# A change to a kernel

A Trainium2 kernel in raw Bass. Each change is traced through the code before it is run; then its result is given, and at the end why.

## The inputs

From the reference program:

~~~python
D_MODEL = 1024
BATCH = 1
SEQ = 256
DEPTH = 2
HEAD_DIM = 64
GROUP_HEADS = 4
GROUP_WIDTH = GROUP_HEADS * HEAD_DIM
N_GROUPS = 4
MIX_WIDTH = N_GROUPS * GROUP_WIDTH
ROPE_THETA = 10000.0
EPS = 1e-6
Q_BLOCK = 128
NEG = -1e30
MLA_Q_RANK = 192
MLA_KV_RANK = 128
MLA_NOPE = 64
MLA_ROPE = 32
MLA_V = 64
MLA_QK = MLA_NOPE + MLA_ROPE
SWA_KV_HEADS = 2
WINDOW = 128
MOBA_BLOCK = 256
MOBA_TOPK = 3
D_FF = 2816
CONV_WIDTH = 3
PLE_DIM = 256
SB_COLS = 3 * GROUP_WIDTH
MLA_COLS = MLA_Q_RANK + MLA_KV_RANK + MLA_ROPE
SWA_COLS = GROUP_WIDTH + 2 * SWA_KV_HEADS * HEAD_DIM
MOBA_COLS = 3 * GROUP_WIDTH
OFF_SB = 0
OFF_MLA = OFF_SB + SB_COLS
OFF_SWA = OFF_MLA + MLA_COLS
OFF_MOBA = OFF_SWA + SWA_COLS
N_IN = OFF_MOBA + MOBA_COLS
kernel_name = 'hybrid_parallel_head_groups_block'
_drawn_inputs = setup_inputs
def setup_inputs(seed: int = 0) -> dict:
    key = jax.random.key(seed)
    ks = jax.random.split(key, 32)
    f32 = jnp.float32
    def nrm(k, shape, fan_in):
        return jax.random.normal(k, shape, f32) * (fan_in ** -0.5)
    def gain(k, shape):
        return 1.0 + 0.05 * jax.random.normal(k, shape, f32)
    L = DEPTH
    return {
        'x': jax.random.normal(ks[0], (BATCH, SEQ, D_MODEL), f32),
        'p': jax.random.normal(ks[1], (DEPTH, BATCH, SEQ, PLE_DIM), f32),
        'positions': jnp.tile(jnp.arange(SEQ, dtype=jnp.int32)[None, :], (BATCH, 1)),
        'attn_norm': gain(ks[2], (L, D_MODEL)),
        'w_in': nrm(ks[3], (L, D_MODEL, N_IN), D_MODEL),
        'mla_q_norm': gain(ks[4], (L, MLA_Q_RANK)),
        'mla_w_uq': nrm(ks[5], (L, MLA_Q_RANK, GROUP_HEADS * MLA_QK), MLA_Q_RANK),
        'mla_kv_norm': gain(ks[6], (L, MLA_KV_RANK)),
        'mla_w_ukv': nrm(ks[7], (L, MLA_KV_RANK, GROUP_HEADS * (MLA_NOPE + MLA_V)), MLA_KV_RANK),
        'mla_q_gain': gain(ks[8], (L, MLA_QK)),
        'mla_k_gain': gain(ks[9], (L, MLA_QK)),
        'swa_q_gain': gain(ks[10], (L, HEAD_DIM)),
        'swa_k_gain': gain(ks[11], (L, HEAD_DIM)),
        'swa_sinks': 0.5 * jax.random.normal(ks[12], (L, GROUP_HEADS), f32),
        'moba_q_gain': gain(ks[13], (L, HEAD_DIM)),
        'moba_k_gain': gain(ks[14], (L, HEAD_DIM)),
        'group_norm': gain(ks[15], (L, MIX_WIDTH)),
        'w_o': nrm(ks[16], (L, MIX_WIDTH, D_MODEL), MIX_WIDTH * 2 * DEPTH),
        'ffn_norm': gain(ks[17], (L, D_MODEL)),
        'w_up': nrm(ks[18], (L, D_MODEL, 2 * D_FF), D_MODEL),
        'conv_w': nrm(ks[19], (L, CONV_WIDTH, 2 * D_FF), CONV_WIDTH),
        'conv_b': 0.01 * jax.random.normal(ks[20], (L, 2 * D_FF), f32),
        'w_down': nrm(ks[21], (L, D_FF, D_MODEL), D_FF * 2 * DEPTH),
        'ple_proj': nrm(ks[22], (L, PLE_DIM, D_MODEL), PLE_DIM * 2 * DEPTH),
        'ple_gate': nrm(ks[23], (L, D_MODEL, D_MODEL), D_MODEL),
    }
def setup_inputs(seed=0):
    import zlib
    import numpy as np
    out = dict(_drawn_inputs(seed))
    spreads = {}
    factors = {'mla_q_norm': 4.667,
     'mla_q_gain': 4.278,
     'mla_k_gain': 4.526,
     'swa_q_gain': 4.066,
     'swa_k_gain': 4.485,
     'swa_sinks': 64.0,
     'moba_q_gain': 4.8,
     'moba_k_gain': 4.567,
     'conv_b': 8.0}
    for name, (base, spread) in spreads.items():
        noise = np.random.default_rng([zlib.crc32(name.encode()), seed]).standard_normal(out[name].shape)
        drawn = base * np.exp(spread * noise) if base else spread * noise
        out[name] = __import__('jax').numpy.asarray(drawn.astype(out[name].dtype))
    for name, factor in factors.items():
        out[name] = (out[name] * factor).astype(out[name].dtype)
    return out
~~~

## The kernel

This version passes the check below. Parts that the changes do not touch are left out, as marked.

~~~python
from contextlib import ExitStack
import numpy as np
import concourse.bass as bass
from concourse import mybir
F32 = mybir.dt.float32
F32R = mybir.dt.float32r
BF16 = mybir.dt.bfloat16
I32 = mybir.dt.int32
ALU = mybir.AluOpType
ACT = mybir.ActivationFunctionType
AX = mybir.AxisListType
P = 128
D = 1024
SEQ = 256
DEPTH = 2
TT = SEQ // P
KT = D // P
H = 4
HD = 64
GW = H * HD
# ... lines 21 to 23 left out
QR, KVR = 192, 128
NOPE, PE_DIM = 64, 32
# ... lines 26 to 34 left out
G_FFN, G_GROUP = 0, D
# ... lines 36 to 38 left out
S_KVN = S_QN + QR
S_SINK = S_KVN + KVR
S_ALL = S_SINK + H
S_ROW = -(-S_ALL // 16) * 16
RING = 3
DEEP = 6
(M_MLA_A, M_MLA_B, M_SB_Q, M_SB_K, M_SB_V, M_MOBA_A, M_MOBA_B, M_SWA_A, M_SWA_B, M_MOBA_V
 ) = range(10)
WIN_PARTS = [(OFF_MLA, MLA_COLS, 0, KT // 2), (OFF_MLA, MLA_COLS, KT // 2, KT // 2),
# ... lines 48 to 52 left out
WO_ROWS = [(0, 2), (2, 2), (6, 1), (7, 1), (4, 2)]
GATE_ROWS = [(0, 2), (2, 2), (4, 2), (6, 1), (7, 1)]
U_WO = len(WIN_PARTS)
U_PROJ = U_WO + len(WO_ROWS)
# ... lines 57 to 67 left out
U_GATE = U_DOWN + STEPS
# ... lines 69 to 73 left out
SLOT = 2048
UP_AT = 32
COLS = ([n * w for _, w, _, n in WIN_PARTS] + [n * D for _, n in WO_ROWS]
# ... lines 77 to 83 left out
ST_L = _cols(8)
# ... lines 85 to 88 left out
RS_MLA, RS_MOBA, RS_SWA = _cols(8), _cols(8), _cols(8)
# ... lines 90 to 92 left out
DENS = [_cols(8) for _ in range(3)]
RDEN = _cols(8)
ST_G = _cols(16)
ST_ALL = _at[0]
GROUP_ORDER = [SB, MLA, MOBA, SWA]
PER_LAYER = {
    "x_squared": 8, "roots": 12, "hn_ready": 4, "xT_ready": 12, "hT_ready": 4, "roots_wide": 1, "row_root": 1,
    "xT_high": 12, "xT_low": 12, "pr_ready": 6, "squared": 7, "sums_ready": 4, "ssk_ready": 1,
    "lat_done": 2, "lat_T": 2, "cT_ready": 2, "mla_up": 2, "mla_up_ready": 4, "v_ready": 6,
# ... lines 102 to 109 stand in the diff
    "proj_done": 3, "pp_ready": 4, "down_done": 3, "x_mlp": 4, "gate_ready": 3, "sigmoid": 4, "ple_term": 4,
    "x_done": 4, "tables": 1, "sg_landed": 16, "uq_landed": 16, "uq2_landed": 16,
    "ukv_landed": 16, "conv_landed": 16, "p_landed": 16, "ng_landed": 16,
}
PAIRED = (0, 2, 1, 3)
GROUPED = (0, 1, 2, 3)
EVEN_ODD = ((slice(0, HD), slice(0, H, 2)), (slice(HD, P), slice(1, H, 2)))
LOW_HIGH = ((slice(0, HD), slice(0, 2)), (slice(HD, P), slice(2, H)))
PART_BANKS = (5, 4, 6)
PART_COLS = (slice(512, 1024), slice(0, 512), slice(1024, 1536))
PARTS = 3
# ... lines 121 to 127 left out
def build(nc, x_in, p_cols, positions, w_in, w_uq, w_ukv, attn_cols, norm_gains,
          small_gains, w_o, w_up, conv_cols, w_down, ple_proj, ple_gate, out):
    with ExitStack() as ctx:
# ... lines 131 to 134 left out
        with nc.sbuf_tensor("raw", [P, DEEP, SLOT], F32) as raw:
            pass
        wl = sb("wl", [P, DEEP, SLOT], F32R)
# ... lines 138 to 148 left out
        above = sb("above", [P, P], BF16)
# ... lines 150 to 152 left out
        with nc.sbuf_tensor("proj_h", [P, SLOT], F32R) as proj_h:
            pass
        hT = sb("hT", [P, KT, SEQ])
        hT_hl = sb("hT_hl", [P, KT * 2 * SEQ + UP_AT], F32R)
# ... lines 157 to 162 left out
        with nc.sbuf_tensor("g_late", [P, 2, STEPS - EARLY, 2, SEQ], F32R) as g_late:
            pass
        hn = sb("hn", [P, TT, D])
        lat = sb("lat", [P, 1280])
        with nc.sbuf_tensor("mT_r", [P, 2 * H * SEQ], F32R) as mT_r:
            pass
        mT = sb("mT", [P, 2, H, SEQ])
        v_moba = sb("v_moba", [P, TT, GW])
        v_swa = sb("v_swa", [P, TT, 2 * HD])
        v_sb = sb("v_sb", [P, TT, GW])
# ... lines 173 to 175 left out
        with nc.sbuf_tensor("pT_l", [P, 2, SEQ], F32R) as pT_l:
            pass
        pT = sb("pT", [P, 2, SEQ])
        pT_h = sb("pT_h", [P, 2, SEQ], F32R)
        ng = sb("ng", [P, 2 * D])
        with nc.sbuf_tensor("uq_l", [P, 2, H * QK], F32R) as uq_l:
            pass
        uq = sb("uq", [P, 2, H * QK])
        with nc.sbuf_tensor("ukv_l", [P, H * 2 * HD], F32R) as ukv_l:
# ... lines 185 to 191 left out
        with nc.sbuf_tensor("pb_r", [P, 1536], F32R) as pb_r:
            pass
        pb = sb("pb", [P, 1536])
        with nc.sbuf_tensor("pt_r", [P, 1536], F32R) as pt_r:
            pass
        pt = sb("pt", [P, 1536])
# ... lines 198 to 200 left out
        ident = sb("ident", [P, P])
# ... lines 202 to 209 left out
        ps = ctx.enter_context(nc.psum_tensor("ps", [P, 8, 512], F32))
        mk = hT[:].rearrange("p k n -> p (k n)")[:, 0:TT * H * QK].rearrange(
            "p (t h n) -> p t h n", t=TT, h=H)
        mq = lat[:, 0:768].rearrange("p (t h n) -> p t h n", t=TT, h=H)
# ... lines 214 to 219 stand in the diff
        def w_high(u):
            a = UP_AT if U_FFN <= u < U_DOWN else 0
            return wh[u % RING][:, a:a + SLOT]
        hT_all, hU_all = (hT_hl[:, a:a + KT * 2 * SEQ].rearrange("p (k a n) -> p k a n", k=KT, a=2)
# ... lines 224 to 237 left out
        raw_landed = [sem(f"raw_landed{n}") for n in range(DEEP)]
        h_made = sem("h_made")
        l_made = sem("l_made")
# ... lines 241 to 251 left out
        F = {name: sem(name) for name in PER_LAYER}
# ... lines 253 to 265 left out
        def stat(a, n=1):
            return st[:, a:a + n]
# ... lines 268 to 271 left out
        def highs(layer, u):
            return layer * (UNITS - len(WHOLE)) + u + 1 - len(WHOLE) if u >= U_FFN else (
                layer * (UNITS - len(WHOLE)) + HIGHS[u + 1])
# ... lines 275 to 279 left out
        def _(sp):
            for t in range(TT):
                sp.dma_start(x[:, t, :], x_in[0, t * P:(t + 1) * P, :]).then_inc(x_landed[t], 16)
            for layer in range(DEPTH):
                base = before(layer)
                def load(src, u):
                    slot, k = u % DEEP, src.shape[1]
                    if layer or u >= DEEP:
                        sp.wait_ge(w_used, layer * UNITS + u - DEEP + 1 + RING)
# ... lines 289 to 318 left out
        def _(pool):
# ... lines 320 to 322 left out
            for j in range(HD // 2):
                freq = float(np.float32(ROPE_THETA ** (-2.0 * j / HD)))
                last = pool.memset(inv_freq[:, j:j + 1], freq)
# ... lines 326 to 345 left out
            for layer in range(DEPTH):
                base = before(layer)
                def low(u, done=ffn_l_made):
                    slot, n = u % DEEP, COLS[u]
                    pool.wait_ge(h_made, highs(layer, u))
                    pool.tensor_tensor(wl[:, slot, 0:n], raw[:, slot, 0:n],
                                       w_high(u)[:, 0:n].bitcast(F32), ALU.subtract
                                       ).then_inc(done, 1)
# ... lines 354 to 387 left out
                def make_tables():
                    for i, c in enumerate((S_SWAQ, S_SWAK, S_MOBAQ, S_MOBAK)):
                        def gain(a, n):
                            return sg[:, a:a + n].unsqueeze(1).broadcast_to([P, TT, n])
                        for o, table, g in (
# ... lines 393 to 395 left out
                            last = pool.tensor_tensor(o, table, g, ALU.mult)
# ... lines 397 to 427 left out
        def _(act):
# ... lines 429 to 433 left out
            for layer in range(DEPTH):
                base = before(layer)
                def high(u, halves=False):
                    slot, n, c = u % DEEP, COLS[u], 0
                    act.wait_ge(raw_landed[slot],
                                (layer * (UNITS // DEEP) + u // DEEP + 1) * 16)
                    last = u - RING
                    while last in WHOLE:
                        last -= RING
                    act.wait_ge(w_used, layer * UNITS + last + 1 + RING)
# ... lines 444 to 447 left out
                    act.activation(w_high(u)[:, c:n], raw[:, slot, c:n], ACT.Copy
                                   ).then_inc(h_made, 1)
                def x_high(n, banks, quarters=range(4)):
                    for k in quarters:
                        t, half = divmod(k, 2)
                        c = slice(4 * half, 4 * half + 4), slice(t * P, (t + 1) * P)
                        if n == 0:
                            act.wait_ge(F["hT_ready"], base["hT_ready"] + k + 1)
                            src = hT[:, c[0], c[1]]
                        else:
                            act.wait_ge(F["xT_ready"], base["xT_ready"] + n + k + 1)
                            src = ps[:, banks[k], :].rearrange("p (k n) -> p k n", k=4)
                        act.activation((hU_h if n == 4 else hT_h)[:, c[0], c[1]], src, ACT.Copy
                                       ).then_inc(F["xT_high"], 1)
                def latent_high(a, unit, layer, name):
                    n = COLS[unit]
                    act.wait_ge(raw_landed[unit], (layer * (UNITS // DEEP) + 1) * 16)
                    act.activation(a[:, 0:n], raw[:, unit, 0:n], ACT.Copy).then_inc(F[name], 1)
                def copied(dst, src, ready, n, done, **kw):
                    if ready == "unit":
                        unit_done(act, layer, n)
                    else:
                        act.wait_ge(F[ready], base[ready] + n)
                    act.activation(dst, src, ACT.Copy, **kw).then_inc(F[done], 1)
# ... lines 472 to 478 left out
                def exps(g, rs, den, order=PAIRED, parts=range(PARTS)):
                    if g:
                        act.wait_ge(F["probs_T"], base["probs_T"] + PARTS * g)
                    else:
                        act.wait_ge(F["pv_ready"], base["pv_ready"] + 1)
                    for part in parts:
                        act.wait_ge(F["softmax_bias"], base["softmax_bias"] + PARTS * g + part + 1)
                        cols = range(ST_ALL)[part_heads(order, part)]
                        w = PART_COLS[part]
                        w = (w.stop - w.start) // len(cols)
                        for i, col in enumerate(cols):
                            c = PART_COLS[part].start + i * w
                            act.activation(pb[:, c:c + w],
                                           ps[:, PART_BANKS[part], i * w:(i + 1) * w], ACT.Exp,
# ... lines 493 to 503 stand in the diff
                    return lat[:, 768 + t * GW:768 + (t + 1) * GW]
                def group_mix(n):
                    g = GROUP_ORDER[n]
                    copied(mixed(True, g),
# ... lines 508 to 532 left out
                act.dma_start(pT[:], p_cols[layer]).then_inc(F["p_landed"], 16)
# ... lines 534 to 566 left out
                act.activation(rot[:, :, 0:H * QK], mq.rearrange("p t h n -> p t (h n)"),
                               ACT.Square).then_inc(F["squared"], 1)
                for t in range(TT):
                    act.activation(
                        tmp[:, t * 256:(t + 1) * 256].rearrange("p (h n) -> p h n", h=H),
                        mkv[:, t, :, 0:NOPE], ACT.Square).then_inc(F["squared"], 1)
# ... lines 573 to 576 left out
                for b in range(3):
                    c = slice(b * 512, (b + 1) * 512)
                    act.wait_ge(F["sb_z"], base["sb_z"] + b + 1)
                    act.activation(sb_e[:, c], ps[:, 4 + b, :], ACT.Abs).then_inc(F["sb_abs"], 1)
                for b in range(3):
                    c = slice(b * 512, (b + 1) * 512)
                    act.wait_ge(F["sb_abs"], base["sb_abs"] + b + 1)
                    act.activation(sb_e[:, c], sb_e[:, c], ACT.Exp, scale=-1.0
                                   ).then_inc(F["sb_exp"], 1)
                for b in range(3):
                    c = slice(b * 512, (b + 1) * 512)
                    act.wait_ge(F["sb_exp"], base["sb_exp"] + b + 1)
# ... lines 589 to 594 left out
                act.activation(rot[:], pr[:, 1], ACT.Square).then_inc(F["squared"], 1)
# ... lines 596 to 615 left out
                for t in range(TT):
                    rooted(pr[:, 1, t, 0:384], ps[:, SWA_BANKS[t], 0:384], t, "unit", M_SWA_B,
                           "pr_ready")
                    act.activation(v_swa[:, t, :], ps[:, SWA_BANKS[t], 384:512], ACT.Identity,
                                   scale=stat(ST_X + 6 + t)).then_inc(F["v_ready"], 1)
# ... lines 621 to 638 left out
                for t in range(TT):
                    for rows, heads in LOW_HIGH:
                        copied(qk_swa[rows, heads, t * P:(t + 1) * P],
                               ps[rows, 2 + t, 0:256].rearrange("p (k n) -> p k n", k=2),
                               "swa_T", 1 + t, "swaT_ready")
                    copied(qk_swa[:, H, t * P:(t + 1) * P], ps[:, 2 + t, 256:384],
                           "swa_T", 1 + t, "swaT_ready")
# ... lines 646 to 651 stand in the diff
                            (layer * (UNITS // DEEP) + U_PROJ // DEEP + 1) * 16)
                act.activation(proj_h[:], raw[:, U_PROJ % DEEP, :], ACT.Copy
                               ).then_inc(F["proj_high"], 1)
                high(13)
                group_squares(2)
                exps(2, RS_SWA, DENS[2], GROUPED)
# ... lines 658 to 663 stand in the diff
                high(U_FFN)
                def pp_out(n):
                    copied(pp[n], ps[:, PROJ_BANKS[n], :], *(
# ... lines 667 to 677 left out
                def low_half(s, half):
                    bank = 4 * (1 - s % 2) + 2 * half
                    unit_done(act, layer, unit_up(s, half))
                    act.activation(low_halves[half], ps[:, bank:bank + 2, SEQ:2 * SEQ], ACT.Copy
                                   ).then_inc(F["low_copied"], 1)
                def taps(s, half):
                    par, bank = s % 2, 4 * (1 - s % 2) + 2 * half
# ... lines 685 to 735 left out
        def _(pe):
            pe.sem_inc(w_used, RING)
            pe.wait_ge(consts_made, 12)
            for layer in range(DEPTH):
# ... lines 740 to 775 left out
                def project_T(u, bank, columns=range(2), blocks=range(KT), halves=False):
                    slot, high = (u % DEEP, w_high(u)) if halves else unit(u)
# ... lines 778 to 799 left out
                def wide(u, n, k0, act_h, act_l, first, last, name=None):
                    slot, high = unit(u)
# ... lines 802 to 813 left out
                def scores(g, q, k):
# ... lines 815 to 822 left out
                    def tile_1(heads, bank):
                        for i, h in enumerate(heads):
                            o = ps[:, bank, i * 256:(i + 1) * 256]
                            pe.matmul(o, q(h)[:, P:SEQ], k(h)[:, 0:SEQ], start=(i == 0),
# ... lines 827 to 829 left out
                        return mm
                    tile_0(PAIRED[0:2])
# ... lines 832 to 842 stand in the diff
                                pe.matmul(o[:, 0:P], ident_b[:], prev_mask[:], start=(i == 0),
                                          stop=False, skip_group_check=True)
# ... lines 845 to 850 stand in the diff
                                         start=False, stop=True, skip_group_check=True)
                    def tile_1(i):
                        h, j = order[i], i % 2
                        return pe.matmul(ps[:, 5 + i // 2, j * 256:(j + 1) * 256],
                                         q(h)[:, P:SEQ], k(h)[:, 0:SEQ], start=False, stop=True,
                                         skip_group_check=True)
                    tile_0(2)
                    tile_1(0)
                    tile_0(3).then_inc(F["upper_rows"], 1)
                    tile_1(1).then_inc(F["scores_ready"], 1)
                    tile_1(2)
                    pe.wait_ge(F["upper_rows"], base["upper_rows"] + g + 1)
# ... lines 863 to 892 stand in the diff
                    name = "xT_low" if lows else "xT_high"
                    pe.wait_ge(F[name], base[name] + 2 * t + 2)
# ... lines 895 to 994 left out
                sb_keys(1, 0).then_inc(F["sb_z"], 1)
# ... lines 996 to 998 left out
                sb_keys(3, 0).then_inc(F["sb_z"], 1)
                sb_keys(1, 1).then_inc(F["sb_z"], 1)
# ... lines 1001 to 1033 left out
                          skip_group_check=True).then_inc(F["sb_minus"], 1)
                pe.wait_ge(F["mT_ready"], base["mT_ready"] + 2)
                mla_T(1)
# ... lines 1037 to 1052 stand in the diff
                    pe.wait_ge(F["group_done"], base["group_done"] + n + 1)
                    for k in range(2):
                        for t in range(TT):
                            mm = pe.transpose(
                                ps[:, 7, k * 256 + t * P:k * 256 + (t + 1) * P],
                                hn[:, t, g * GW + k * P:g * GW + (k + 1) * P], ident[:])
                    mm.then_inc(F["groups_T"], 1)
                def project_out(n, banks=range(4)):
                    k0, m = WO_ROWS[n]
                    act_h, act_l = mixed(True, k0 // 2), mixed(False, k0 // 2)
                    last = n == len(WO_ROWS) - 1
                    slot, high = unit(U_WO + n)
                    for b in banks:
                        t, half = divmod(b, 2)
                        cols = [slice(k * D + half * 512, k * D + half * 512 + 512)
                                for k in range(m)]
                        tok = slice(t * P, (t + 1) * P)
                        if last and b == 0:
                            for k, c in enumerate(cols):
                                pe.matmul(ps[:, b, :], act_h[:, k0 % 2 + k, tok], high[:, c],
                                          start=False, stop=False, skip_group_check=True)
                                pe.matmul(ps[:, b, :], act_h[:, k0 % 2 + k, tok], wl[:, slot, c],
                                          start=False, stop=False, skip_group_check=True)
                            pe.wait_ge(F["mix_low"], base["mix_low"] + 4)
                            for k, c in enumerate(cols):
                                mm = pe.matmul(ps[:, b, :], act_l[:, k0 % 2 + k, tok], high[:, c],
                                               start=False, stop=k == m - 1,
                                               skip_group_check=True)
                        else:
                            for k, c in enumerate(cols):
                                mm = split_product(ps[:, b, :], act_h[:, k0 % 2 + k, tok],
                                                   act_l[:, k0 % 2 + k, tok], high[:, c],
                                                   wl[:, slot, c], n == 0 and k == 0,
                                                   last and k == m - 1)
                        if last and b < 3:
                            mm.then_inc(F["wo_done"], 1)
                    if b == 3:
# ... lines 1090 to 1095 stand in the diff
                        mm = pe.transpose(ps[:, t, j * P:(j + 1) * P], rot[:, t, j * P:(j + 1) * P],
                                          ident[:])
                    mm.then_inc(F["moba_T"], 1)
                pe.wait_ge(F["pr_ready"], base["pr_ready"] + 6)
                pe.wait_ge(F["v_ready"], base["v_ready"] + 4)
                project_tile(M_MOBA_V, 0, (2, 3), 0)
                group_T(0)
# ... lines 1103 to 1110 stand in the diff
                    for j in range(3):
# ... lines 1112 to 1140 stand in the diff
                def project_p(n):
                    slot, _ = unit(U_PROJ)
                    t, half = divmod(n, 2)
                    for k in range(2):
                        c = slice(k * D + half * 512, k * D + half * 512 + 512)
                        tok = slice(t * P, (t + 1) * P)
                        mm = split_product(ps[:, PROJ_BANKS[n], :], pT_h[:, k, tok],
# ... lines 1148 to 1155 left out
                pe.wait_ge(F["proj_low"], base["proj_low"] + 2)
# ... lines 1157 to 1162 left out
                def up(s, half):
                    slot, high = unit(unit_up(s, half))
                    if half == 0 and s > 1:
                        pe.wait_ge(F["conv_done"], base["conv_done"] + (s - 1) * 4)
                    for j in range(2):
# ... lines 1168 to 1170 left out
                        bank = 4 * (1 - s % 2) + 2 * half + j
# ... lines 1172 to 1204 left out
                slot, high = unit(U_GATE)
# ... lines 1206 to 1249 left out
        def _(dve):
            tt, stt, ts = dve.tensor_tensor, dve.scalar_tensor_tensor, dve.tensor_scalar
# ... lines 1252 to 1280 left out
            def rope_tables():
# ... lines 1282 to 1284 left out
                for a in range(2):
                    dve.tensor_copy(rope_c32[:, :, a * 16:(a + 1) * 16], rope_c[:, :, 0:32:2])
                    last = dve.tensor_copy(rope_s32[:, :, a * 16:(a + 1) * 16],
                                           rope_s[:, :, a * 32:(a + 1) * 32:2])
                last.then_inc(rope_done, 1)
# ... lines 1290 to 1299 left out
            for layer in range(DEPTH):
# ... lines 1301 to 1308 left out
                def x_low(n, banks, quarters=range(4)):
                    for k in quarters:
# ... lines 1311 to 1313 left out
                        src = hT[o] if n == 0 else ps[:, banks[k], :].rearrange(
# ... lines 1315 to 1318 left out
                def latent_low(o, a, unit, n, high, low):
                    dve.wait_ge(F[high], n)
                    c = slice(0, COLS[unit])
                    tt(o[:, c], raw[:, unit, c], a[:, c].bitcast(F32), ALU.subtract
                       ).then_inc(F[low], 1)
                def rotate(i, c, n):
# ... lines 1325 to 1327 left out
                    src, r, o = view(pr[:, 1]), view(rot), view(tmp2)
                    last = tt(r, src, gc[:, i].unsqueeze(2).broadcast_to([P, TT, n, HD]), ALU.mult)
                    for a in range(2):
                        last = tt(o[:, :, :, a * w:(a + 1) * w],
# ... lines 1332 to 1335 left out
                def rotated(kh, name):
                    if kh == H:
                        tt(rot[:], rot[:], tmp2, ALU.add).then_inc(F[name], 1)
                        return
                    for t in range(TT):
                        order = [ap[:, t, 0:GW].rearrange("p (a b n) -> p b a n", a=2, b=2)
# ... lines 1342 to 1347 left out
                def low(u, halves=False):
                    slot, n, c = u % DEEP, COLS[u], 0
                    if halves:
                        c = n // 2
                        dve.wait_ge(F["sbq_high"], base["sbq_high"] + 1)
                        tt(wl[:, slot, 0:c], raw[:, slot, 0:c], w_high(u)[:, 0:c].bitcast(F32),
                           ALU.subtract).then_inc(F["sbq_low"], 1)
# ... lines 1355 to 1360 stand in the diff
                    tt(mixed(False, g), ps[:, 7, :].rearrange("p (k n) -> p k n", k=2),
                       mixed(True, g).bitcast(F32), ALU.subtract).then_inc(F["mix_low"], 1)
# ... lines 1363 to 1377 left out
                def row_max(g, rs, order=PAIRED, sinks=None):
                    if g:
                        dve.wait_ge(F["probs_ready"], base["probs_ready"] + 8 * g)
                    for part in range(PARTS):
                        heads = part_heads(order, part)
                        def col(a):
                            return st[:, a + heads.start:a + heads.stop:heads.step or 1]
                        n = len(range(ST_ALL)[heads])
                        dve.wait_ge(F["scores_ready"], base["scores_ready"] + PARTS * g + part + 1)
                        chained(dve.tensor_reduce(
                            col(MX), ps[:, PART_BANKS[part], :].rearrange("p (h n) -> p h n", h=n),
                            AX.X, ALU.max))
                        if sinks is None:
                            stt(col(NB), col(MX), -1.0, col(rs), ALU.mult, ALU.mult
                                ).then_inc(F["softmax_bias"], 1)
                            continue
                        h0 = heads.start % H
                        sink = sg[:, sinks + h0:sinks + h0 + n]
                        chained(tt(col(MX), col(MX), col(rs), ALU.mult))
                        chained(tt(col(MX), col(MX), sink, ALU.max))
                        ts(col(NB), col(MX), -1.0, None, ALU.mult
# ... lines 1399 to 1418 stand in the diff
                def group_norm(n):
# ... lines 1420 to 1428 stand in the diff
                    for k in range(4):
                        turned(layer, k)
                    x_low(0, AT_START)
                    latent_low(wl[:, M_MLA_B], pt_r, M_MLA_B, 1, "mla_high", "mla_low")
# ... lines 1433 to 1441 left out
                for t in range(TT):
                    last = ts(tmp[:, 768 + t * P:768 + (t + 1) * P], neg_ones[:],
                              stat(ST_X + 6 + t), -1.0, ALU.mult, ALU.mult)
                last.then_inc(F["roots_wide"], 1)
# ... lines 1446 to 1450 left out
                for a, c, w in ((ST_L, 0, QR), (ST_L + 2, QR, KVR), (ST_PE, QR + KVR, PE_DIM)):
                    last = dve.tensor_reduce(stat(a, 2), rot[:, :, c:c + w], AX.X, ALU.add)
                sums_made(last, 1)
                def rope32(o, src, scratch, shape):
# ... lines 1455 to 1461 left out
                    for a in range(2):
                        last = tt(two[(*at, slice(a * 16, a * 16 + 16))],
# ... lines 1464 to 1474 left out
                for t in range(TT):
                    for j, (c, w, g) in enumerate(((0, QR, S_QN), (QR, KVR, S_KVN))):
                        v = pr[:, 0, t, c:c + w]
                        last = stt(v, v, stat(ST_L + 4 + 2 * j + t), sg[:, g:g + w], ALU.mult,
                                   ALU.mult)
                    last.then_inc(F["lat_done"], 1)
# ... lines 1481 to 1483 left out
                for o, w, h in ((uq_l, uq, uq_h), (ukv_l, ukv, ukv_h)):
                    tt(o[:], w[:], h[:].bitcast(F32), ALU.subtract).then_inc(F["up_low"], 1)
                for t in range(TT):
                    dve.wait_ge(F["cT_ready"], base["cT_ready"] + t + 1)
                    tok = slice(t * P, (t + 1) * P)
                    tt(cT_l[:, :, tok], ps[:, 4 + t, 0:384].rearrange("p (k n) -> p k n", k=3),
                       cT_h[:, :, tok].bitcast(F32), ALU.subtract).then_inc(F["cT_low"], 1)
                def sb_rooted(rows, heads, bank, scale):
                    c = ps[rows, bank, :].rearrange("p (k n) -> p k n", k=2)
                    stt(qk_sb[rows, heads, :], c, scale,
                        rrow[rows].unsqueeze(1).broadcast_to([rows.stop - rows.start, 2, SEQ]),
                        ALU.mult, ALU.mult).then_inc(F["sbT_ready"], 1)
# ... lines 1496 to 1543 left out
                low(8)
                dve.wait_ge(F["tables"], base["tables"] + 1)
                rotate(2, 0, H)
                low(9)
# ... lines 1548 to 1557 stand in the diff
                dve.wait_ge(F["ng_landed"], base["ng_landed"] + 16)
                group_norm(0)
                keys_scaled(ST_S, 2, 7)
                dve.wait_ge(F["moba_T"], base["moba_T"] + 2)
                rotate(0, 0, H)
# ... lines 1563 to 1589 stand in the diff
                        t, c = quarter(b)
                        if b < 3:
                            dve.wait_ge(F[name], base[name] + b + 1)
                        else:
                            unit_done(dve, layer, unit)
                        tt(x[:, t, c], x[:, t, c], ps[:, b, :], ALU.add).then_inc(F[done], 1)
# ... lines 1596 to 1601 left out
                def summed(s, half):
                    bank = 4 * (1 - s % 2) + 2 * half
                    dve.wait_ge(F["low_copied"], base["low_copied"] + 2 * s + half + 1)
                    o = ps[:, bank:bank + 2, 0:SEQ]
                    tt(o, o, low_halves[half], ALU.add).then_inc(F["halves_summed"], 1)
                    dve.wait_ge(F["halves_summed"], base["halves_summed"] + 2 * s + half + 1)
                def taps(s, half):
                    par, bank = s % 2, 4 * (1 - s % 2) + 2 * half
                    for tap, name, before in ((1, "tap1", "tap2"), (0, "conv_done", "tap1")):
                        d = 2 - tap
                        for j in range(2):
# ... lines 1613 to 1616 left out
                            stt(o, ps[:, bank + j, 0:SEQ - d], conv[:, tap, f:f + 1], o,
                                ALU.mult, ALU.add).then_inc(F[name], 1)
                def product(s):
# ... lines 1620 to 1622 left out
                    tt(g, g, cv[s % 2][:, 2:4, :], ALU.mult).then_inc(F["prod"], 1)
# ... lines 1624 to 1642 left out
                for b in range(4):
# ... lines 1644 to 1648 left out
                    tt(x[:, t, c], x[:, t, c], hn[:, t, c], ALU.add).then_inc(F["x_done"], 1)
# ... lines 1650 to 1680 left out
~~~

## The check

Each version is built for the chip and then run in the instruction-level simulator with its race detector on. The run must end, and the outputs must be finite and agree with the reference within bounds. A version can fail by a data race, a semaphore race, a deadlock, NaN or inf, wrong values, a read of memory that it has not written, or a refusal by the build. The simulator fills memory that was never written with NaN and refuses most reads of bytes that still belong to an earlier tile.

## Change 1, to the kernel above

~~~diff
--- before.py
+++ after.py
@@ -102,8 +102,8 @@
     "mla_qk": 2, "mla_T": 2, "mT_ready": 4, "rrow_ready": 1, "uq_zero": 1, "up_high": 2, "up_low": 2, "cT_low": 2, "proj_high": 2, "proj_low": 2, "mla_high": 1, "mla_low": 1, "mla_a_high": 1, "mla_a_low": 1, "sbq_high": 1, "sbq_low": 1, "moba_qk": 1,
     "moba_T": 2, "mobaT_ready": 6, "swa_qk": 1, "swa_T": 2, "swaT_ready": 6, "sbT_ready": 3,
     "scores_ready": 9, "upper_rows": 3, "softmax_bias": 9, "sink_arg": 3,
-    "sink_exp": 1, "probs_ready": 24, "probs_T": 9, "pt_ready": 9, "pv_ready": 4,
-    "out_low": 1, "group_out": 4, "group_sq": 8, "group_done": 4, "sb_z": 3, "sb_abs": 3, "sb_exp": 3,
+    "sink_exp": 1, "probs_ready": 24, "probs_T": 9, "pt_ready": 7, "pv_ready": 4, "o_copied": 4, "o_T": 4, "pt_last": 2,
+    "out_low": 1, "group_out": 3, "group_sq": 8, "group_done": 4, "sb_z": 3, "sb_abs": 3, "sb_exp": 3,
     "sb_log": 3, "sb_soft": 3, "sp_high": 3, "sp_low": 3, "sb_minus": 3, "sb_probs": 3, "groups_T": 4, "mix_ready": 4, "mix_low": 4,
     "wo_done": 3, "x_mid": 4, "low_copied": 2 * STEPS, "halves_summed": 2 * STEPS, "tap2": 4 * STEPS, "tap1": 4 * STEPS, "conv_done": 4 * STEPS,
     "silu": STEPS, "prod": STEPS, "g_high": STEPS, "g_low": STEPS,
@@ -214,6 +214,7 @@
         mkv = pr[:, 0].rearrange("p t (h n) -> p t h n", h=H)
         pp = [pr[:, t, half] for t in range(TT) for half in range(2)]
         sb_e, sb_sp = pb, pt
+        oT = lat[:, 0:512]
         cT_h, cT_l = (a[:, 0:768].rearrange("p (k n) -> p k n", k=3) for a in (pb_r, pt_r))
         sp_h = [gT_h[:, 0].rearrange("p k n -> p (k n)"), gT_h[:, 1].rearrange("p k n -> p (k n)"),
                 gT_l[:, 0].rearrange("p k n -> p (k n)")]
@@ -493,11 +494,19 @@
                                            bias=stat(NB + col), scale=stat(rs + col),
                                            accum_out=stat(den + col)
                                            ).then_inc(F["probs_ready"], 1)
+                def probs_last(g):
+                    act.wait_ge(F["pv_ready"], base["pv_ready"] + g + 1)
+                    copied(pt[:, PART_COLS[2]], ps[:, PART_BANKS[2], :], "probs_T",
+                           PARTS * (g + 1), "pt_last")
                 def group_squares(n):
                     c = GROUP_ORDER[n] * GW
-                    act.wait_ge(F["group_out"], base["group_out"] + n + 1)
+                    if n:
+                        act.wait_ge(F["group_out"], base["group_out"] + n)
+                    else:
+                        act.wait_ge(F["o_T"], base["o_T"] + 1)
                     for t in range(TT):
-                        act.activation(junk(t), hn[:, t, c:c + GW], ACT.Square,
+                        src = hn[:, t, c:c + GW] if n else ps[:, 3, t * GW:(t + 1) * GW]
+                        act.activation(junk(t), src, ACT.Square,
                                        accum_out=stat(ST_G + 4 * n + t)
                                        ).then_inc(F["group_sq"], 1)
                 def junk(t):
@@ -646,6 +655,7 @@
                 group_squares(1)
                 exps(1, RS_MOBA, DENS[1])
                 group_mix(1)
+                probs_last(1)
                 act.wait_ge(F["p_landed"], base["p_landed"] + 16)
                 act.activation(pT_h[:], pT[:], ACT.Copy).then_inc(F["proj_high"], 1)
                 act.wait_ge(raw_landed[U_PROJ % DEEP],
@@ -658,6 +668,7 @@
                 act.wait_ge(F["sink_arg"], base["sink_arg"] + PARTS)
                 act.activation(stat(SNK, 8), stat(SNK, 8), ACT.Exp).then_inc(F["sink_exp"], 1)
                 group_mix(2)
+                probs_last(2)
                 high(14)
                 group_squares(3)
                 group_mix(3)
@@ -832,11 +843,13 @@
                     tile_1(PAIRED[0:2], 5).then_inc(F["scores_ready"], 1)
                     tile_0(PAIRED[2:4]).then_inc(F["scores_ready"], 1)
                     tile_1(PAIRED[2:4], 6).then_inc(F["scores_ready"], 1)
-                def half_scores(g, q, k, prev_mask, order):
+                def masks(g, prev_mask):
                     for i in range(4):
                         pe.matmul(ps[:, 4, i * P:(i + 1) * P], ident_b[:], causal[:],
                                   start=(i == 0), stop=False, skip_group_check=True)
-                    for bank in (5, 6):
+                    for bank in (6, 5):
+                        if bank == 5:
+                            pe.wait_ge(F["o_copied"], base["o_copied"] + g + 1)
                         for i in range(2):
                             o = ps[:, bank, i * 256:(i + 1) * 256]
                             if prev_mask is not None:
@@ -845,6 +858,7 @@
                             pe.matmul(o[:, P:256], ident_b[:], causal[:],
                                       start=(i == 0 and prev_mask is None), stop=False,
                                       skip_group_check=True)
+                def half_scores(g, q, k, order):
                     def tile_0(i):
                         h = order[i]
                         return pe.matmul(ps[:, 4, h * P:(h + 1) * P], q(h)[:, 0:P], k(h)[:, 0:P],
@@ -863,30 +877,48 @@
                     tile_0(0)
                     tile_1(3)
                     tile_0(1).then_inc(F["scores_ready"], 2)
-                def probs_T(g):
-                    for part, used in enumerate((2, 6, 8)):
+                def probs_T(g, parts=range(PARTS)):
+                    for part in parts:
+                        used = (2, 6, 8)[part]
                         pe.wait_ge(F["probs_ready"], base["probs_ready"] + 8 * g + used)
                         for j in range(4):
                             c = PART_COLS[part].start + j * P
                             mm = pe.transpose(ps[:, PART_BANKS[part], j * P:(j + 1) * P],
                                               pb[:, c:c + P], ident[:])
                         mm.then_inc(F["probs_T"], 1)
+                def head_out(i, bank):
+                    return ps[(i % 2) * HD:(i % 2 + 1) * HD, bank,
+                              (i // 2) * 256:(i // 2 + 1) * 256]
                 def pv(g, v, bank, order=PAIRED):
                     for part in range(PARTS):
-                        pe.wait_ge(F["pt_ready"], base["pt_ready"] + PARTS * g + part + 1)
+                        if g and part == 2:
+                            pe.wait_ge(F["pt_last"], base["pt_last"] + g)
+                        else:
+                            pe.wait_ge(F["pt_ready"],
+                                       base["pt_ready"] + (2 * g + 1 if g else 0) + part + 1)
                         if part == 1:
-                            for h in range(H):
-                                pe.matmul(ps[:, bank, h * HD:(h + 1) * HD],
-                                          pt[:, h * P:(h + 1) * P], v(h, 0), start=True,
-                                          stop=True, skip_group_check=True)
+                            for i, h in enumerate(order):
+                                pe.matmul(head_out(i, bank)[:, 0:P], v(h, 0),
+                                          pt[:, h * P:(h + 1) * P], start=True, stop=True,
+                                          skip_group_check=True)
                             continue
-                        for i, h in enumerate(order[part:part + 2]):
-                            for k in range(TT):
-                                c = PART_COLS[part].start + i * 256 + k * P
-                                mm = pe.matmul(ps[:, bank, 256 + h * HD:256 + (h + 1) * HD],
-                                               pt[:, c:c + P], v(h, k), start=(k == 0),
+                        for k in range(TT):
+                            for i in (part, part + 1):
+                                c = PART_COLS[part].start + (i - part) * 256 + k * P
+                                mm = pe.matmul(head_out(i, bank)[:, P:SEQ], v(order[i], k),
+                                               pt[:, c:c + P], start=(k == 0),
                                                stop=(k == TT - 1), skip_group_check=True)
                     mm.then_inc(F["pv_ready"], 1)
+                def o_turned(n, bank, order=PAIRED):
+                    pe.wait_ge(F["o_copied"], base["o_copied"] + n + 1)
+                    for t in range(TT):
+                        o = ps[:, bank, t * GW:(t + 1) * GW].rearrange(
+                            "p (a b n) -> p a b n", a=2, b=2)
+                        for j in range(2):
+                            mm = pe.transpose(o[:, :, j, :] if order == PAIRED else o[:, j],
+                                              oT[:, j * 256 + t * P:j * 256 + (t + 1) * P],
+                                              ident[:])
+                    mm.then_inc(F["o_T"], 1)
                 def latent_B(t, lows):
                     tok = slice(t * P, (t + 1) * P)
                     pe.wait_ge(F["mla_low"], base["mla_low"] + 1)
@@ -1037,16 +1069,15 @@
                 project(M_SWA_B, SWA_BANKS, 0)
                 pe.wait_ge(F["pr_ready"], base["pr_ready"] + 4)
                 pe.wait_ge(F["sb_probs"], base["sb_probs"] + 3)
-                for t in range(TT):
-                    for h in range(H):
-                        o = ps[:, 3, t * 256 + h * HD:t * 256 + (h + 1) * HD]
-                        c = PAIRED.index(h) * 256 + t * P
-                        mm = pe.matmul(o, sb_e[:, c:c + P], v_sb[:, 0, h * HD:(h + 1) * HD],
-                                       start=True, stop=(t == 0), skip_group_check=True)
-                        if t == 1:
-                            mm = pe.matmul(o, sb_e[:, 1024 + h * P:1024 + (h + 1) * P],
-                                           v_sb[:, 1, h * HD:(h + 1) * HD], start=False,
-                                           stop=True, skip_group_check=True)
+                for j in range(2):
+                    for k in range(TT):
+                        for i in (2 * j, 2 * j + 1):
+                            h = PAIRED[i]
+                            c = slice(1024 + h * P, 1024 + (h + 1) * P) if k else slice(
+                                i * 256, (i + 1) * 256)
+                            mm = pe.matmul(head_out(i, 3)[:, k * P:SEQ],
+                                           v_sb[:, k, h * HD:(h + 1) * HD], sb_e[:, c],
+                                           start=(k == 0), stop=(k == 1), skip_group_check=True)
                 mm.then_inc(F["pv_ready"], 1)
                 def group_T(n):
                     g = GROUP_ORDER[n]
@@ -1090,6 +1121,7 @@
                         mm.then_inc(w_used, 1)
                 pe.wait_ge(F["mT_ready"], base["mT_ready"] + 4)
                 scores(0, lambda h: mT[0:QK, 0, h, :], lambda h: mT[0:QK, 1, h, :])
+                o_turned(0, 3)
                 pe.wait_ge(F["moba_qk"], base["moba_qk"] + 1)
                 for t in range(TT):
                     for j in range(4):
@@ -1103,8 +1135,8 @@
                 project_tile(M_MOBA_V, 1, (2, 3), 0, part=range(0, 4))
                 probs_T(0)
                 project_tile(M_MOBA_V, 1, (2, 3), 0, part=range(4, KT))
-                pe.wait_ge(F["mix_low"], base["mix_low"] + 1)
-                pv(0, lambda h, k: mkv[:, k, h, NOPE:], 7)
+                pv(0, lambda h, k: mkv[:, k, h, NOPE:], 5)
+                masks(1, None)
                 pe.wait_ge(F["v_ready"], base["v_ready"] + 6)
                 pe.wait_ge(F["swa_qk"], base["swa_qk"] + 1)
                 for t in range(TT):
@@ -1112,29 +1144,37 @@
                         mm = pe.transpose(ps[:, 2 + t, j * P:(j + 1) * P],
                                           pr[:, 1, t, j * P:(j + 1) * P], ident[:])
                     mm.then_inc(F["swa_T"], 1)
+                pe.wait_ge(F["mix_low"], base["mix_low"] + 1)
+                o_turned(1, 7)
                 pe.wait_ge(F["mobaT_ready"], base["mobaT_ready"] + 6)
                 half_scores(1, lambda h: qk_moba[(h % 2) * HD:(h % 2 + 1) * HD, h, :],
                             lambda h: qk_moba[(h % 2) * HD:(h % 2 + 1) * HD, H + h // 2, :],
-                            None, PAIRED)
+                            PAIRED)
                 project_out(0, (0, 1))
                 pe.wait_ge(F["swaT_ready"], base["swaT_ready"] + 6)
                 project_out(0, (2,))
+                probs_T(1, (0, 1))
                 group_T(1)
+                probs_T(1, (2,))
                 project_out(0, (3,))
-                probs_T(1)
+                pv(1, lambda h, k: v_moba[:, k, h * HD:(h + 1) * HD], 5)
+                masks(2, above)
                 pe.wait_ge(F["mix_low"], base["mix_low"] + 2)
-                pv(1, lambda h, k: v_moba[:, k, h * HD:(h + 1) * HD], 7)
+                o_turned(2, 7)
                 half_scores(2, lambda h: qk_swa[(h // 2) * HD:(h // 2 + 1) * HD, h, :],
                             lambda h: qk_swa[(h // 2) * HD:(h // 2 + 1) * HD, H, :],
-                            above, GROUPED)
+                            GROUPED)
                 project_out(1, (0, 1, 2))
+                probs_T(2, (0, 1))
                 group_T(2)
+                probs_T(2, (2,))
                 project_out(1, (3,))
-                probs_T(2)
+                pv(2, lambda h, k: v_swa[:, k, (h // 2) * HD:(h // 2 + 1) * HD], 5,
+                   GROUPED)
                 pe.wait_ge(F["mix_low"], base["mix_low"] + 3)
-                pv(2, lambda h, k: v_swa[:, k, (h // 2) * HD:(h // 2 + 1) * HD], 7,
-                   GROUPED)
-                project_out(2)
+                project_out(2, (0, 1))
+                o_turned(3, 7, GROUPED)
+                project_out(2, (2, 3))
                 project_out(3, (0, 1, 2))
                 group_T(3)
                 project_out(3, (3,))
@@ -1355,6 +1395,14 @@
                     dve.wait_ge(h_made, highs(layer, u))
                     tt(wl[:, slot, c:n], raw[:, slot, c:n], w_high(u)[:, c:n].bitcast(F32),
                        ALU.subtract).then_inc(l_made, 1)
+                def low_half(u, part):
+                    slot, n = u % DEEP, COLS[u] // 2
+                    c = slice(part * n, (part + 1) * n)
+                    dve.wait_ge(h_made, highs(layer, u))
+                    last = tt(wl[:, slot, c], raw[:, slot, c], w_high(u)[:, c].bitcast(F32),
+                              ALU.subtract)
+                    if part:
+                        last.then_inc(l_made, 1)
                 def group_low(n):
                     g = GROUP_ORDER[n]
                     dve.wait_ge(F["mix_ready"], base["mix_ready"] + n + 1)
@@ -1399,20 +1447,23 @@
                            ).then_inc(F["softmax_bias"], 1)
                         tt(col(SNK), sink, col(MX), ALU.subtract).then_inc(F["sink_arg"], 1)
                 def probs_out(g):
-                    group_low(g)
                     dve.wait_ge(F["pv_ready"], base["pv_ready"] + g + 1)
-                    for part in range(PARTS):
+                    for part in range(2 if g else PARTS):
                         dve.wait_ge(F["probs_T"], base["probs_T"] + PARTS * g + part + 1)
                         dve.tensor_copy(pt[:, PART_COLS[part]], ps[:, PART_BANKS[part], :]
                                         ).then_inc(F["pt_ready"], 1)
+                    group_low(g)
                 def group_cols(ap, n):
                     c = GROUP_ORDER[n] * GW
                     return ap[:, :, c:c + GW]
                 def out_heads(n):
                     return group_cols(hn, n).rearrange("p t (h n) -> p t h n", h=H)
-                def divided(n, bank, den, pv_n):
-                    dve.wait_ge(F["pv_ready"], base["pv_ready"] + pv_n)
+                def out_copied(n, bank):
+                    dve.wait_ge(F["pv_ready"], base["pv_ready"] + n + 1)
+                    dve.tensor_copy(oT, ps[:, bank, :]).then_inc(F["o_copied"], 1)
+                def divided(n, bank, den):
                     chained(dve.reciprocal(stat(RDEN, 8), stat(den, 8)))
+                    dve.wait_ge(F["o_T"], base["o_T"] + n + 1)
                     tt(out_heads(n), ps[:, bank, :].rearrange("p (t h n) -> p t h n", t=TT, h=H),
                        stat(RDEN, 8).rearrange("p (t h) -> p t h", t=TT).unsqueeze(3)
                        .broadcast_to([P, TT, H, HD]), ALU.mult).then_inc(F["group_out"], 1)
@@ -1420,9 +1471,9 @@
                     dve.wait_ge(F["roots"], base["roots"] + (7 + n if n else 6))
                     c = GROUP_ORDER[n] * GW
                     for t in range(TT):
-                        last = stt(hn[:, t, c:c + GW], hn[:, t, c:c + GW],
-                                   stat(ST_G + 4 * n + 2 + t),
-                                   ng[:, G_GROUP + c:G_GROUP + c + GW], ALU.mult, ALU.mult)
+                        o, g = hn[:, t, c:c + GW], ng[:, G_GROUP + c:G_GROUP + c + GW]
+                        src = o if n else ps[:, 3, t * GW:(t + 1) * GW]
+                        last = stt(o, src, stat(ST_G + 4 * n + 2 + t), g, ALU.mult, ALU.mult)
                     last.then_inc(F["group_done"], 1)
                 if layer == 0:
                     dve.wait_ge(gcol_landed, 16)
@@ -1548,10 +1599,7 @@
                 keys_scaled(ST_B, H, 5)
                 chained(rotate(3, GW, H))
                 rotated(H, "moba_qk")
-                dve.wait_ge(F["pv_ready"], base["pv_ready"] + 1)
-                dve.tensor_copy(group_cols(hn, 0),
-                                ps[:, 3, :].rearrange("p (t n) -> p t n", t=TT)
-                                ).then_inc(F["group_out"], 1)
+                out_copied(0, 3)
                 dve.wait_ge(F["squared"], base["squared"] + 7)
                 head_sums(ST_S, 2, tmp2, 4)
                 row_max(0, RS_MLA)
@@ -1563,27 +1611,31 @@
                 chained(rotate(1, GW, 2))
                 probs_out(0)
                 rotated(2, "swa_qk")
-                divided(1, 7, DENS[0], 2)
+                out_copied(1, 5)
+                divided(1, 7, DENS[0])
                 low(11)
                 row_max(1, RS_MOBA)
                 group_norm(1)
                 low(12)
                 probs_out(1)
+                out_copied(2, 5)
+                divided(2, 7, DENS[1])
+                row_max(2, RS_SWA, GROUPED, S_SINK)
+                group_norm(2)
                 dve.wait_ge(F["proj_high"], base["proj_high"] + 2)
                 tt(wl[:, U_PROJ % DEEP, :], raw[:, U_PROJ % DEEP, :], proj_h[:].bitcast(F32),
                    ALU.subtract).then_inc(F["proj_low"], 1)
-                divided(2, 7, DENS[1], 3)
-                tt(pT_l[:], pT[:], pT_h[:].bitcast(F32), ALU.subtract).then_inc(F["proj_low"], 1)
-                row_max(2, RS_SWA, GROUPED, S_SINK)
-                group_norm(2)
-                low(13)
                 probs_out(2)
                 dve.wait_ge(F["probs_ready"], base["probs_ready"] + 24)
                 dve.wait_ge(F["sink_exp"], base["sink_exp"] + 1)
                 chained(tt(stat(DENS[2], 8), stat(DENS[2], 8), stat(SNK, 8), ALU.add))
-                low(14)
-                divided(3, 7, DENS[2], 4)
+                low(13)
+                out_copied(3, 5)
+                low_half(14, 0)
+                divided(3, 7, DENS[2])
+                low_half(14, 1)
                 group_norm(3)
+                tt(pT_l[:], pT[:], pT_h[:].bitcast(F32), ALU.subtract).then_inc(F["proj_low"], 1)
                 group_low(3)
                 def add_to_x(name, unit, done, quarters=range(4)):
                     for b in quarters:
~~~

### Trace

1. Hunks, in order.
- `PER_LAYER`: `pt_ready` 9→7, `group_out` 4→3, new `o_copied` 4, `o_T` 4, `pt_last` 2.
- `oT = lat[:, 0:512]`: a new view over columns shared with `mq`.
- ACT: `probs_last(g)` copies bank 6 to `pt[:, 1024:1536]`. `group_squares(0)` reads bank 3 after `o_T`.
- ACT order: `probs_last(1)` and `probs_last(2)` each follow their `group_mix`.
- PE: `masks` split from `half_scores`, banks 4, 6, 5. `probs_T` takes parts. `head_out`, a transposed `pv` and `o_turned` are new.
- PE: SB product transposed in bank 3; `pv` moves from bank 7 to bank 5; the schedule is reordered.
- DVE: `low_half`, `out_copied`, `divided` waiting on `o_T`, `group_norm(0)` from bank 3, `group_low` at the end of `probs_out`, a new order.

2. Semaphore totals. `pt_ready`: `range(2 if g else PARTS)` gives 3+2+2 = 7. `pt_last`: two calls. `o_copied`: `out_copied(0..3)`, 4. `o_T`: four `o_turned`. `group_out`: `divided` for n = 1, 2, 3, so 3, and `group_squares(n)` waits for n. In `pv`, g=0 waits 1, 2, 3; g=1 waits `2*1+1+0+1` = 4, then 5, then `pt_last` 1; g=2 waits 6, 7, then `pt_last` 2. All meet their increments.

3. Layout of the transposed outputs. `head_out(i, bank)` puts head `order[i]` at partitions 64·(i%2), columns 256·(i//2), tokens 0–255. `o_turned` transposes `oT[:, j*256 + t*128 ...]`, yielding columns (a, n) for head `order[2j+a]`. For PAIRED (0,2,1,3), j=0 gives heads 0, 2 and `o[:, :, 0, :]` names heads 2a+0 = 0, 2; j=1 gives 1, 3 in `o[:, :, 1, :]`. For GROUPED, j=1 gives 2, 3 in `o[:, 1]`. The destination is token × (t h n), as `divided` reads it.

4. Do start flags destroy partial sums? In `pv`, part 0 runs k=0 for i=0 (partitions 0–63) and i=1 (64–127), then k=1 for both. The Trainium skill's PSUM page says a `first_mm` clears bits over the bank × the quadrants written, so i=1's start leaves quadrants 0–1 alone. Part 1's starts come after part 0's sums closed, and only bits are cleared. Part 2 uses i=2, 3, again separate quadrants, with `c = 1024 + (i-2)*256 + k*128`. The SB loop has the same shape: for j=0, k=0 writes i=0 and 1 over 256 columns, k=1 adds to `[:, 128:256]`; for j=1 the columns are 256–511. Its k=1 source is `1024 + h*P`, and its k=0 source `i*256` equals the old `PAIRED.index(h)*256`. Sums survive.

5. Bank 5 during `pv(0)`. Bank 5 holds transposed part 0; does the product overwrite it before it is read? The first write follows `pt_ready` 1, incremented by the DVE copy of bank 5. At g=1 that is value 4, at g=2 value 6. DVE then reads bank 4 (and bank 6 at g=0) and ACT reads bank 6 at g=1, 2: other banks. No collision.

6. `masks(1)`, `masks(2)`. Bank 4 is free after `pt_ready` 2 or 5; bank 6 after `pt_ready` 3 or `pt_last` 1; both are waited for in `pv`. Bank 5 waits `o_copied` g+1 = 2 or 3, posted by `out_copied(1,5)` or `out_copied(2,5)`. The later `start=False` score matmuls find bits from these starts; no intervening PE instruction names banks 4–6 between mask and score. With `prev_mask` None, columns 0–127 keep clear bits and are overwritten.

7. `oT` overwrites. `out_copied(0)` needs `pv_ready` 1; `mla_T(1)` precedes the SB product on PE, and the TensorE page says matmuls complete in program order. `out_copied(1)` needs `pv_ready` 2, after `o_turned(0)`; `out_copied(2)` needs 3, after `o_turned(1)`; `out_copied(3)` needs 4, after `o_turned(2)`. Could `tmp2` share those columns? Its definition is left out; nothing printed places it in `lat[:, 0:512]`.

8. Banks 3 and 7. `o_turned(0,3)` overwrites bank 3 only after `o_copied` 1. ACT squares it after `o_T` 1, DVE `group_norm(0)` reads it after `roots`. `project_tile(M_MOBA_V, 1, (2, 3), ...)` stands after `group_T(0)`, which waits `group_done` 1, so bank 3 has been read. The tile-0 call, whose body is left out, is given bank pair (2, 3); read as one bank per tile, it takes bank 2. Bank 7: `o_turned(1)` follows `mix_low` 1, `o_turned(2)` `mix_low` 2, `o_turned(3)` `mix_low` 3; each `group_T` follows `group_done`, past `divided`. `group_norm(0)` has one PSUM input, allowed.

9. Does a cycle arise from moving `group_low` later? `probs_out(1)` copies parts 0, 1, then waits `mix_ready` 2. ACT runs `exps(1)`, then `group_mix(1)` on `groups_T` 2; PE issues `probs_T(1,(0,1))`, then `group_T(1)` on `group_done` 2, which DVE posted earlier in `group_norm(1)`. `probs_last(1)` needs `probs_T` 6, after `group_T(1)`, and `pv_ready` 2. `pv(1)` then gets `pt_last` 1 and DVE proceeds to `out_copied(2)`. PE's `mix_low` 2 comes from the finished `group_low(1)`. `divided(2)` needs `o_T` 3, issued before `half_scores(2)`, which feeds `row_max(2)`. No ring.

10. Group 2 tail. `high(13)` needs unit 10 used, by `project_out(0,(3,))`, ahead of `pv(1)`. `high(14)` needs unit 11, by `project_out(1,(3,))`, ahead of `pv(2)`. DVE: `probs_out(2)`, `low(13)`, `out_copied(3)` on `pv_ready` 4. PE reaches `o_turned(3)` past `project_out(2,(0,1))`, whose unit 12 low came from `low(12)`. Then `low_half(14,0)` takes columns 0–1023, `divided(3)` gets `o_T` 4, `low_half(14,1)` takes 1024–2047 and increments `l_made` once. The order of `l_made` stays 12, 13, 14. It ends without a stall.

11. `pT_l` shares bytes with `pT`, an in-place elementwise subtraction after `proj_high` 2; PE waits `proj_low` 2, and nothing before `group_norm(3)` on DVE needs `project_p`. `pt` part 2 is written by ACT after `pv_ready` g+1, so the previous `pv` has read it.

12. Could ACT reach `group_squares(0)` before supplying `mT_ready` 4, which PE needs before `o_turned(0,3)`? Those ACT lines are left out; the printed lines show no such inversion.

13. Weighing: no fault found. The riskiest access is `pv` writing bank 5 while it recently held probabilities, closed by `pe.wait_ge(F["pt_ready"], ...)` before part 0 and `o_copied` in `masks`. What remains open is unseen aliasing of `tmp2` and the 3-D destination of `pe.transpose`, on which the Trainium skill does not say. The forecast is a pass.

Verdict before the run: it passes the check (chance of passing: 80 in 100).

### Result

The version passed the check. It also gave the right result on a Trainium2 chip.

## Why change 1 passed

A near version failed with a data race:

~~~text
RaceCondition: Single-core race (core 0)
READ(hT_hl) without proper synchronization with prior op WRITE(hT_hl) which is DVE instruction #147, but this READ is only synchronized with DVE instructions through #146.
Prior Instruction I-6109 : DVE TensorTensor wait:S[mix_ready]>=3 out=[dt.float32r@hT_hl_set+3328:[[4128, 128], [512, 2], [1, 256]]] in=[dt.float32@ps_set+3584:[[4096, 128], [1, 512]], dt.float32@hT_hl_set+3072:[[4128, 128], [512, 2], [1, 256]]] op=AluOpType.subtract  update:S[mix_low]++1
[cut]
~~~

From that version to this one:

~~~diff
--- before.py
+++ after.py
@@ -1172,6 +1172,6 @@
                 pv(2, lambda h, k: v_swa[:, k, (h // 2) * HD:(h // 2 + 1) * HD], 5,
                    GROUPED)
+                pe.wait_ge(F["mix_low"], base["mix_low"] + 3)
                 project_out(2, (0, 1))
-                pe.wait_ge(F["mix_low"], base["mix_low"] + 3)
                 o_turned(3, 7, GROUPED)
                 project_out(2, (2, 3))
~~~

The place that breaks most easily is `project_out(2, ...)`. `WO_ROWS[2]` is `(6, 1)`, so it takes `mixed(False, 3)`. Since `n` is not last, `split_product` uses that low half at once. DVE writes it in `group_low(2)`, now at the end of `probs_out(2)`, behind the two copies that post `pt_ready` 6 and 7. So PE's waits in `pv(2)` reach only the copy before that write, and `pt_last` comes from ACT. The line that closes it is `pe.wait_ge(F["mix_low"], base["mix_low"] + 3)` placed before `project_out(2, (0, 1))`.

The near version had that wait after `project_out(2, (0, 1))`. Its message names the write: DVE, `wait:S[mix_ready]>=3`, output at hT_hl offset 3328, which is 6·512 + 256, the low half at block 6. The read was synchronized only through DVE #146, and the write is #147; #146 is likely the `pt_ready` copy. The reading instruction is not named; it is likely a matmul of `project_out(2, (0, 1))`. The rule, from the code and the message: a wait on an earlier increment of an engine does not cover that engine's later write. Before the change the wait stood ahead of `pv(2)`.

The trace in hindsight. But the case's decisive wait was used only for bank 7: step 8 cites `o_turned(3)` following `mix_low` 3, and step 10 checks unit 12's weights for `project_out(2,(0,1))`, not its activation low half. Step 13 named bank 5 in `pv` as riskiest, which closes, but the near version broke elsewhere. Steps 7, 8 and 12 leaned on left-out lines (`tmp2`, the `project_tile` body, ACT order). The pass settles, for the simulator, `tmp2` and the transpose destination; the chip run gave the right result too.

To carry over. When a producer on one engine is moved behind increments that a consumer already waits for, list each later read of the produced buffer and check that its own wait stands before the first of them, not only before the reuse of a bank.
